# A change to a kernel

A Trainium2 kernel in raw Bass. Each change is traced through the code before it is run; then its result is given, and at the end why.

## The inputs

From the reference program:

~~~python
D_MODEL = 1024
BATCH = 1
SEQ = 512
DEPTH = 1
HEAD_DIM = 64
GRID_W = 64
NA_HEADS = 8
NA_KH = 8
NA_KW = 16
DIL_CONFIGS = ((128, 1), (512, 4), (2048, 16))
DIL_HEADS_PER_GROUP = 4
DIL_HEADS = DIL_HEADS_PER_GROUP * len(DIL_CONFIGS)
DIL_QBLOCK = 64
ROT_DIM = HEAD_DIM // 4
ROPE_THETA = 500000.0
D_FF = -(-8 * D_MODEL // (3 * 256)) * 256
EPS = 1e-6
NEG_INF = -1e30
WA = NA_HEADS * HEAD_DIM
WB = DIL_HEADS * HEAD_DIM
WB_OUT = DIL_HEADS_PER_GROUP * HEAD_DIM
W_IN = 3 * WA + 3 * WB + 2 * D_MODEL
f32 = jnp.float32
DEPTH_2 = 2
CTX_LEN = 256
N_MIXERS = 2
NORM_EPS = 1e-6
ATTN_HEADS = 16
ATTN_KV_HEADS = 4
HEAD_DIM_2 = D_MODEL // ATTN_HEADS
ATTN_GROUP = ATTN_HEADS // ATTN_KV_HEADS
Q_WIDTH = ATTN_HEADS * HEAD_DIM_2
KV_WIDTH = ATTN_KV_HEADS * HEAD_DIM_2
QKV_WIDTH = Q_WIDTH + 2 * KV_WIDTH
AXIS_DIM = HEAD_DIM_2 // 2
ROPE_THETA_2 = 10000.0
Q_BLOCK = 128
HGRN_WIDTH = D_MODEL
HGRN_EXPAND = 128
HGRN_HEADS = HGRN_WIDTH // HGRN_EXPAND
HGRN_DK = HGRN_EXPAND
def setup_inputs(seed=0):
    out = dict(first_inputs(seed))
    for name, value in second_inputs(seed + 1).items():
        if name != "x":
            out[name + "_2"] = value
    return out
def setup_inputs(seed=0):
    import zlib
    import numpy as np
    out = dict(_drawn_inputs(seed))
    spreads = {}
    factors = {'b_ada': 3.108,
     'g_norm1': 8.0,
     'g_norm2': 3.509,
     'b_gate': 8.0,
     'g_qa': 8.0,
     'g_ka': 8.0,
     'g_qb': 8.0,
     'g_kb': 8.0,
     'rpb': 8.0,
     'ctx_2': 4.189,
     'norm_mix_w_2': 3.746,
     'norm_ffn_w_2': 2.685,
     'attn_q_norm_2': 8.0,
     'attn_k_norm_2': 8.0,
     'hgrn_out_norm_2': 24.217}
    for name, (base, spread) in spreads.items():
        noise = np.random.default_rng([zlib.crc32(name.encode()), seed]).standard_normal(out[name].shape)
        drawn = base * np.exp(spread * noise) if base else spread * noise
        out[name] = __import__('jax').numpy.asarray(drawn.astype(out[name].dtype))
    for name, factor in factors.items():
        out[name] = (out[name] * factor).astype(out[name].dtype)
    return out
~~~

## The kernel

This version passes the check below. Parts that the changes do not touch are left out, as marked.

~~~python
from collections import namedtuple
from contextlib import ExitStack
import numpy as np
import concourse.bass as bass
from concourse import mybir
F32 = mybir.dt.float32
F32R = mybir.dt.float32r
BF16 = mybir.dt.bfloat16
U8 = mybir.dt.uint8
ALU = mybir.AluOpType
ACT = mybir.ActivationFunctionType
AX = mybir.AxisListType
NT = 512
NC = 256
TT = NT + NC
# ... lines 16 to 21 left out
FT = 22
# ... lines 23 to 73 left out
        lo = (i // b) % 2 == 0
# ... lines 75 to 80 left out
COLS = {}
# ... lines 82 to 85 left out
    COLS[_name] = (_n, _c)
    _n += _c
NCOLS = _n
def seg(a, n):
    return ((a, n),)
def ktiles(t0, n):
    return tuple(seg(128 * t, 128) for t in range(t0, t0 + n))
# ... lines 93 to 100 left out
class Cell:
    def __init__(self, ap, free=()):
        self.ap, self.rdy, self.free, self.busy = ap, [], list(free), False
class Ring:
    def __init__(self, aps, free=()):
        self.cells = [Cell(a, free) for a in aps]
        self.n = 0
    def peek(self):
        return self.cells[self.n % len(self.cells)]
    def next(self):
        c = self.cells[self.n % len(self.cells)]
        self.n += 1
        return c
class Unit:
    pass
# ... lines 116 to 121 stand in the diff
Dma = namedtuple("Dma", "queue dst src waits name")
Table = namedtuple("Table", "name")
Split = namedtuple("Split", "unit t_free")
Setup = namedtuple("Setup", "t_col")
Silu = namedtuple("Silu", "x t_in t_done")
Square = namedtuple("Square", "x out acc n t_x t_free t_acc first on t_add")
# ... lines 128 to 132 left out
Chunk = namedtuple("Chunk", "out terms first last waits t_done")
# ... lines 134 to 146 left out
Resid = namedtuple("Resid", "x src gate n t_mm t_gate t_x t_done")
# ... lines 148 to 150 left out
LowerB = namedtuple("LowerB", "t_in")
# ... lines 152 to 171 left out
Final = namedtuple("Final", "x gain r t_in t_done")
class Waiter:
    def __init__(self, eng, sems):
        self.eng, self.sems, self.seen = eng, sems, {}
    def wait_ge(self, *toks):
# ... lines 177 to 183 left out
def build_program(nc, t_in, out):
    plan = []
    count, last = {}, {}
    def put(step):
        plan.append(type(step)(*map(frozen, step)))
    def tick(name, n=1):
        count[name] = count.get(name, 0) + n
        last[name[0]] = (name, count[name])
        return (name, count[name])
    def all_now():
        return [last[e] for e in "pavg" if e in last]
    dma_names = []
    def dma(queue, dst, src, *waits, name=None):
        if name is None:
            name = f"d{len(dma_names)}"
        if name not in dma_names:
            dma_names.append(name)
        put(Dma(queue, dst, src, list(waits), name))
        return tick(name, 16)
    base = [16512]
    def place(name, shape, dt, at):
        return nc.alloc_sbuf_tensor_at(name, shape, dt, offset=at)
    def fixed(name, n, dt=F32, size=4):
        at = base[0]
        base[0] += (n * size + 31) // 32 * 32
        return place(name, [128, n], dt, at), at
    XL, _ = fixed("XL", 8 * NT)
    XC, XC_at = fixed("XC", 8 * NC)
    HLh, _ = fixed("HLh", 8 * NT, F32R)
    HLl, _ = fixed("HLl", 8 * NT, F32R)
# ... lines 214 to 219 left out
    CONST, _ = fixed("CONST", 640)
    COL, _ = fixed("COL", NCOLS)
    MOD1, _ = fixed("MOD1", 48)
    MOD2, _ = fixed("MOD2", 96)
    MOD3, _ = fixed("MOD3", 96)
# ... lines 225 to 230 stand in the diff
    MODS = (MOD1, MOD2, MOD3)
    PS = nc.alloc_psum_tensor("PS", [128, 8 * 512], F32)
    banks = [Cell(PS[:, 512 * i:512 * i + 512]) for i in range(8)]
    scores = Ring([PS[:, 0:768], PS[:, 1024:1792]])
    free_banks = [4, 5, 6, 7]
    def take():
        return banks[free_banks.pop(0)]
    def give(b, *tok):
        b.free = list(flat(tok))
        free_banks.append(banks.index(b))
    def claim(on):
        if on:
            for i in range(4):
                banks[i].free = scores.cells[i // 2].free
                free_banks.append(i)
        else:
            for i in range(4):
                free_banks.remove(i)
            for i, c in enumerate(scores.cells):
                c.free = banks[2 * i].free + banks[2 * i + 1].free
    def col(name, k=0):
        return COL[:, COLS[name][0] + k:COLS[name][0] + k + 1]
    units, adas = [], []
    hbm = [0]
    def getunit(src, rows, cols):
        u = Unit()
        u.key = (src, rows, cols)
        u.nk, u.n = len(rows), sum(n for _, n in cols)
        u.k, u.first_at, u.rel, u.rel_at = len(units), len(plan), None, None
        locate(u)
        shape = lambda t: t[:, 0:u.sz].rearrange("p (k n) -> p k n", k=u.nk)
        u.buf = RAW[u.k % NRAW][:, 0:u.sz]
        u.w, u.hi, u.lo = shape(RAW[u.k % NRAW]), shape(SHI[u.k % NSPL]), shape(SLO[u.k % NSPL])
        u.raw, u.tok = f"d_raw{u.k % NRAW}", ("g_lo", u.k + 1)
        u.t_raw = (u.raw, 16 * (u.k // NRAW + 1))
        units.append(u)
        return u
# ... lines 268 to 273 left out
        u.key, u.nk, u.n = (src, m), 1, USZ
        locate(u)
        u.buf, u.raw = cell.ap, cell.raw
        u.t_free, u.at = list(cell.free), cell.at
# ... lines 278 to 280 left out
    def release(u, tok):
        u.rel, u.rel_at = tok, len(plan)
    def with_splits(steps):
        at, p = [], 0
# ... lines 285 to 290 left out
        done, n = [], 0
        for i, st in enumerate(steps):
# ... lines 293 to 303 left out
    work = [0.0]
    def arena(specs, free, end=END):
        at, rings = AR, {}
        for name, (n, cols, dt, size) in specs.items():
# ... lines 308 to 317 left out
    def after(key):
        while key not in emitted:
            yield "wait"
# ... lines 321 to 324 left out
    def weave(*pairs):
        left = [[g, w, 0.0, False] for g, w in pairs]
        now = 0.0
        while left:
            known = len(emitted)
            for p in sorted(left, key=lambda q: q[2]):
                before = work[0]
                got = next(p[0], "end")
                if got == "wait":
# ... lines 334 to 342 left out
    def run(gen):
        for _ in gen:
            pass
    def main_with(bg, main, every):
        for i, _ in enumerate(main, 1):
            if i % every == 0:
                next(bg, None)
    def bgz(main, every=4):
        i = 0
        for got in main:
            if got == "wait":
# ... lines 354 to 360 left out
        for _ in range(n):
# ... lines 362 to 377 left out
    def ada_load(layer, m, cell=None):
# ... lines 379 to 389 left out
        cell.free, cell.at = [t], len(plan)
# ... lines 391 to 396 left out
    def mod(layer, part, k, ctxv=0):
        if layer == 0:
            return MOD1[:, 8 * part + k:8 * part + k + 1]
        j = 2 * (8 * part + k) + ctxv
        return MODS[layer][:, j:j + 1]
    def mtok(layer, m):
        while (layer, m) not in mod_tok:
            next(background[0])
        return mod_tok[(layer, m)]
    coef_n = [0]
    def coef(layer, part, g, ctxv=0):
        c0 = 8 * (coef_n[0] % 6)
        coef_n[0] += 1
        o = COEF[:, c0:c0 + 8]
        s = MOD1[:, 8 * part:8 * part + 8] if layer == 0 else MODS[layer][:, 16 * part + ctxv:16 * part + 16:2]
        t_mod = [mtok(layer, 8 * part + k) for k in range(8)]
        t = tick("v_coef")
        put(Coef(o, s, COL[:, COLS[g][0]:COLS[g][0] + 8], t_mod))
        return [o[:, k:k + 1] for k in range(8)], t
    def broadcast_c(rows, cells, wait):
        toks = []
        for row, c in zip(rows, cells):
            d = dma("act", c, t_in["k_crow"][row, :].partition_broadcast(128), wait)
# ... lines 420 to 423 left out
    def square(sq, k, x, t_x):
        a = sq.cell.ap[:, 0:sq.T]
        if k == 0:
            sq.tok = [tick("a_sq")]
            put(Square(x, a, a, sq.T, t_x, sq.cell.free, None, True, None, None))
            return
        s = sq.f.next()
        t_sq = tick("a_sq")
        on = "v" if k == 7 else "g"
        t_add = tick(on + "_sqadd")
        put(Square(x, s.ap[:, 0:sq.T], a, sq.T, t_x, s.free, [t_sq] + sq.tok, False, on, t_add))
        s.free = [t_add]
        sq.tok = [t_add]
    def rstd(sq):
        a = sq.cell.ap[:, 0:sq.T]
        b = take()
        work[0] += 4 * sq.T
        t_mm, t_ln, t_rs = tick("p_stat"), tick("a_ln"), tick("a_rs")
        put(Rstd(a, sq.T, b.ap[:, 0:sq.T], b.free, sq.tok, t_mm, t_ln, t_rs))
        give(b, t_ln)
        return sq.cell, t_rs
    def norm_tile(k, xs, rdy, T, rs, cf, t_cf, sh, t_sh, W, h, h_free):
        (r, t_r), s = rs, W["f"].next()
        t1, t2 = tick("v_nf"), tick("a_nhi")
        put(NormA(xs[k], cf, r.ap[:, 0:T], s.ap[:, 0:T], T, [t_r, t_cf, rdy[k]], s.free, t1, h[k][0], sh, t_sh, h_free, t2))
        r.free = [t1]
        return k, s.ap[:, 0:T], s, sh, t1, t2
    def norm_low(k, x, s, sh, t1, t2, W, h, h_rdy, h_free):
        t3 = tick("v_nlo")
# ... lines 453 to 467 stand in the diff
            for k in range(0, u.nk, 2):
                end = k + 2 >= u.nk
                terms = [(u.hi[:, j, c0:c0 + 128], u.lo[:, j, c0:c0 + 128], h[j][0], h[j][1], rdy[j])
                         for j in range(k, min(k + 2, u.nk))]
                work[0] += 3 * sum(h[j][0].shape[1] for j in range(k, min(k + 2, u.nk)))
                t = tick("p_mm") if end else None
                put(Chunk(o, terms, k == 0, end, [u.tok] + (t_free if k == 0 else []), t))
                if not end:
                    yield
            toks.append(t)
        return toks
    def accum(us_of, hid, parts, stats=()):
        m = 0
        while m < 8:
            ua, wide = us_of(128 * m)
            n = sum(u.nk for u in ua)
            for c in range(0, wide, 128):
                t_xs = []
                for c0, T, gate, X, x_rdy in parts:
                    b = take()
                    j = 0
                    for u in ua:
                        terms = [(u.hi[:, k, c:c + 128], u.lo[:, k, c:c + 128], hid[j + k].hi[:, c0:c0 + T],
                                  hid[j + k].lo[:, c0:c0 + T], hid[j + k].rdy) for k in range(u.nk)]
                        work[0] += 3 * T * u.nk
                        end = j + u.nk == n
# ... lines 494 to 496 left out
                    gc, t_g = gate(m)
# ... lines 498 to 512 left out
    def pipelined(jobs):
        tail = iter(())
        for job in jobs:
            while True:
                try:
                    got = next(job)
                except StopIteration as end:
                    new = end.value or iter(())
                    break
                if got == "wait":
                    yield next(tail, "wait")
                else:
                    next(tail, None)
                    yield
            yield from tail
            tail = new
        yield from tail
    def squared(src, t_mm, T, W):
        s = W["f"].next()
        t = tick("a_hsq")
        put(HSq(src, s.ap[:, 0:T], t_mm, s.free, t))
        return s, t
    def headnorm(sq, bank, src, t_mm, T, gain, W, dst, t_dfree, views=None):
        s, t1 = sq
        b2 = take()
        r = W["r"].next()
        work[0] += 4 * T
        t2, t3, t4, t5 = tick("p_head"), tick("a_hln"), tick("a_hrs"), tick("v_head")
# ... lines 541 to 543 left out
        s.free = [t2]
        give(b2, t3)
        r.free = [t5]
        give(bank, t5)
        return t5
    def roped(n, t_n, T, perm, W, dst, t_dfree, t_rope, dview=None, xview=None):
# ... lines 550 to 556 left out
        n.free = [t9]
        r2.free = [t9]
# ... lines 559 to 586 left out
    def attention(items, W, finish):
        st, exps, dgs = {}, {}, {}
# ... lines 589 to 667 left out
        for i in range(n + 4):
# ... lines 669 to 673 left out
            if read:
                done = normed(*s3(pairs[i - 3]))
# ... lines 676 to 691 left out
    def out_split(o, t_o, src, hi, lo, t_free):
        t1, t2 = tick("a_ohi"), tick("g_olo")
        put(OutSplit(src, hi, lo, t_o, t_free, t1, t2))
        o.free = [t1, t2]
# ... lines 696 to 701 stand in the diff
        items[0]["needs"] = needs
        items[-1]["scored"] = name + " scored"
        items[-1]["done"] = name + " done"
        return items
    d_col = dma("sp", COL[:, :], t_in["k_cols"])
# ... lines 707 to 713 left out
    xl = [XL[:, NT * k:NT * k + NT] for k in range(8)]
    xc = [XC[:, NC * k:NC * k + NC] for k in range(8)]
    xl_rdy, xc_rdy = [[d_xl] for _ in range(8)], [[] for _ in range(8)]
    hl = [(HLh[:, NT * k:NT * k + NT], HLl[:, NT * k:NT * k + NT]) for k in range(8)]
    hc = [(HCh[:, NC * k:NC * k + NC], HCl[:, NC * k:NC * k + NC]) for k in range(8)]
    hl_rdy, hc_rdy = [[] for _ in range(8)], [[] for _ in range(8)]
    eps, tiny = SMALL[:, 0:1], SMALL[:, 5:6]
    gq8, gqb8, gaq8 = SMALL[:, 2:3], SMALL[:, 3:4], SMALL[:, 4:5]
# ... lines 722 to 724 left out
    W = arena({"va": (1, 4 * 512, F32, 4), "qa": (4, 512, F32, 4), "vb": (1, 3 * 4 * 256, F32, 4),
               "qb": (6, 512, F32, 4), "mk": (1, 1536, F32, 4), "bi": (5, 384, F32, 4), "e": (4, 384, F32, 4),
               "f": (4, 512, F32, 4), "pt": (3, 768, F32, 4), "r": (2, 512, F32, 4), "o": (2, 128, F32, 4), "dg": (2, 128, F32, 4),
               "m": (8, 8, F32, 4)}, [])
# ... lines 729 to 741 left out
    st = Stats(NT, W)
# ... lines 743 to 751 left out
        u, toks = v_tiles.unit, []
# ... lines 753 to 763 left out
        late = None
# ... lines 765 to 777 left out
    toks = started()
    t_first = mod_tok[(0, 15)]
    for c in (W["va"].cells + W["qa"].cells + W["vb"].cells + W["qb"].cells + W["e"].cells):
        c.free = [t_first]
# ... lines 782 to 794 left out
        src = vscr.rearrange("(r c) n -> c r n", r=8)[16 * t:16 * t + 16, :, :]
        va_tok.append(dma("sp", va[:, t, :], src, vn_read, t_first))
    bg = ada(0, range(16, 48))
# ... lines 798 to 860 left out
        src = o.ap.rearrange("p (c r) -> p c r", r=8)
# ... lines 862 to 867 left out
        toks = []
# ... lines 869 to 942 left out
        t1 = tick("a_vcopy")
# ... lines 944 to 972 left out
    weave((attention(heads, W, first_out), 0.6), (bgz(pipelined(dense)), 1.0))
    def lat_part(gate):
# ... lines 975 to 981 stand in the diff
            for q in range(2):
                for off in (0, 8):
# ... lines 984 to 1018 left out
            yield
            if p:
# ... lines 1021 to 1029 stand in the diff
        def out_of(g):
            tiles = groups[g]
# ... lines 1032 to 1044 stand in the diff
                t1 = tick("a_silu")
                put(SiluF(b.ap[:, 0:T], f.ap[:, c0:c0 + T], t, f.free, t1))
# ... lines 1047 to 1056 stand in the diff
                put(Up(f.ap[:, c0:c0 + T], b.ap[:, 0:T], h.hi[:, c0:c0 + T], h.lo[:, c0:c0 + T], t, t1, t2,
                               h.free, t3, t4))
                give(b, t2)
                fr += [t3, t4]
# ... lines 1061 to 1072 stand in the diff
    claim(True)
    cbc[1] = cbc[2] = (cb, broadcast_c([1, 2], cb, blk))
# ... lines 1075 to 1122 stand in the diff
            t5 = headnorm(s1, b1, b1.ap, t1, NT, g, W, n.ap, n.free)
            yield
            r2 = headnorm(s2, b2, b2.ap[:, 0:NC], t2, NC, g, W, cell.ap[:, NT:TT], cell.free)
            yield
            yield
            cell.rdy = [roped(n, t5, NT, perm2, W, cell.ap[:, 0:NT], cell.free, d_rope2), r2]
            for _ in range(4):
                yield
            emitted.add(name)
        yield
        return tail()
    def lhs_cat(i, k):
# ... lines 1135 to 1137 left out
        return hc[k][0][:, 128 * j:128 * j + 128], hc[k][1][:, 128 * j:128 * j + 128], hc_rdy[k]
    v2 = W["v"].cells[0].ap.rearrange("p (t n) -> p t n", t=6)
    v2_tok = []
# ... lines 1141 to 1149 stand in the diff
        for kind, t, h in todo:
            c0 = 128 * t + (0 if kind == "l" else NT)
            k0, n = (0, TT) if kind == "l" else (NT, NC)
# ... lines 1153 to 1166 left out
        return res
    def make2(it, o, t_o):
        h, c0 = it["hs"], it["c0"]
# ... lines 1170 to 1182 stand in the diff
    for i in range(8):
        if i < 7:
            dense += [after(f"att {i - 1} scored")] if i > 0 else []
            dense += [qtile(i + 1)]
# ... lines 1187 to 1210 stand in the diff
               "R": (1, 2 * NT, F32, 4), "A": (1, NT, F32, 4), "kt": (1, TT, F32, 4), "S": (4, 128, F32, 4),
               "f": (1, NT, F32, 4), "r": (1, NT, F32, 4), "hh": (2, NT, F32R, 4), "hl": (2, NT, F32R, 4),
               "hm": (1, 7 * 128, U8, 1), "pe": (4, 8, F32, 4), "de": (4, 8, F32, 4)}, blk)
    hid = hids(W)
    vx = Cell(place("vx", [128, 6 * 256], F32, XC_at)[:, :], blk)
# ... lines 1216 to 1240 stand in the diff
        lnf = g.ap[:, d:TT + d]
        t_z = []
        for b, t, (c0, T, _, _) in zip(bs, toks, cat):
# ... lines 1244 to 1249 left out
        def tail():
            kc, xc_ = W["kk"].next(), W["xy"].next()
            t_f, t_kk, t_g, t_k = tick("v_f"), tick("v_kk"), tick("a_lng"), tick("a_lnk")
# ... lines 1253 to 1256 left out
            pend, dec = W["pe"].next(), W["de"].next()
# ... lines 1258 to 1265 left out
            emitted.add(f"gate {h} {d}")
            yield
# ... lines 1268 to 1277 stand in the diff
        give(bs[0], t)
        q.rdy = [t]
        H[("q", h)] = q
# ... lines 1281 to 1290 stand in the diff
        give(bs[0], t)
        t_s = tick("a_sigm", 3)
        put(Sigm(s.ap, [t], t_s[1] - 3))
        s.rdy = [t_s]
# ... lines 1295 to 1297 left out
    def hscan(h, O):
# ... lines 1299 to 1302 left out
        lats = ([0, 1, 2, 3], [3, 2, 1, 0])
        t_eke, t_eqe = {}, {}
        def keys(d):
            xcell, _, pend, _, t_pd = H[(h, d)]
# ... lines 1307 to 1310 left out
        def queries(d):
            xcell, _, pend, _, t_pd = H[(h, d)]
# ... lines 1313 to 1374 left out
        cells = [H[(h, d)][0] for d in range(2)]
        done = {}
# ... lines 1377 to 1426 left out
        R = W["R"].next()
        t = tick("g_diag")
        put(DiagK(R.ap[:, 0:NT], kf.ap[:, 0:NT], kb.ap[:, 0:NT], [kf.rdy, kb.rdy], R.free, t))
        kf.free = [kf.rdy, t]
        kb.free = [kb.rdy, t]
# ... lines 1432 to 1437 left out
        t1, t2 = tick("p_diag"), tick("a_diag")
        put(DiagQ(R.ap[:, 0:NT], q.ap, b.ap, At.ap, [t, q.rdy], b.free, t1, At.free, t2))
        R.free = [t1]
# ... lines 1441 to 1458 left out
        now = all_now()
# ... lines 1460 to 1501 left out
    def hwo(h0, stats=()):
        yield from after(f"head {h0 + 1}")
        yield from accum(lambda c0: ([getunit("hwo", ktiles(h0, 2), seg(c0, 512))], 512),
                         heads_out[h0:h0 + 2], [lat_part(gates(2, 2, 0))], stats)
        emitted.add(f"out of heads {h0}")
# ... lines 1507 to 1510 left out
        c.rdy = []
# ... lines 1512 to 1515 left out
    heads_out = [hid[h % 2] for h in range(6)] + [Hid(spare[0], spare[1], []), Hid(spare[2], spare[3], [])]
    dense = []
    for h in range(8):
        dense += [hgate(h, 0), hgate(h, 1), hq(h)]
        dense += [hv(h // 2)] if h % 2 == 0 else []
# ... lines 1521 to 1543 stand in the diff
        for n in [*count, "a_hi", "g_lo", *(f"d_raw{i}" for i in range(NRAW))]:
            S[n] = ctx.enter_context(nc.semaphore("s_" + n))
        block = ctx.enter_context(nc.Block())
        @block.sync
        def _(eng):
            sp = Waiter(eng, S)
            eng.dma_start(plan[0].dst, plan[0].src).then_inc(S[plan[0].name], 16)
            for _, x in load_order():
                if type(x) is Dma:
                    sp.wait_ge(x.waits)
                    eng.dma_start(x.dst, x.src).then_inc(S[x.name], 16)
                else:
                    sp.wait_ge(x.t_free)
                    src = t_in["k_w"][x.off:x.off + 128 * x.sz].rearrange("(p n) -> p n", p=128)
                    eng.dma_start(x.buf, src).then_inc(S[x.raw], 16)
            for n in dma_names:
                sp.wait_ge((n, count[n]))
        @block.scalar
        def _(eng):
# ... lines 1563 to 1572 left out
            def split(st):
                u = st.unit
                a.wait_ge(u.t_raw, st.t_free)
                eng.activation(u.hi, u.w, ACT.Copy).then_inc(S["a_hi"], 1)
# ... lines 1577 to 1584 left out
            def norm_a(st):
                a.wait_ge(st.t_done, st.t_bias, st.t_hfree)
                eng.activation(st.hi, st.out, ACT.Identity, bias=st.bias).then_inc(S["a_nhi"], 1)
# ... lines 1588 to 1615 left out
            def osplit(st):
                a.wait_ge(st.t_in, st.t_free)
                eng.activation(st.hi, st.src, ACT.Copy).then_inc(S["a_ohi"], 1)
            def gate(st):
                a.wait_ge(st.t_mm, st.t_free)
                eng.activation(st.out, st.src, ACT.Sigmoid, bias=st.bias).then_inc(S["a_gate"], 1)
            def gsum(st):
                a.wait_ge(st.t_add, st.t_free)
                eng.activation(st.hi, st.s1, ACT.Copy).then_inc(S["a_ghi"], 1)
# ... lines 1625 to 1627 left out
            def up(st):
                a.wait_ge(st.t_mul, st.t_free)
                eng.activation(st.hi, st.f, ACT.Copy).then_inc(S["a_uhi"], 1)
            def lowerb(st):
                a.wait_ge(("v_lb", 3))
                eng.activation(LB[:, 1:3, :], LB[:, 1:3, :], ACT.Exp).then_inc(S["a_lb"], 1)
# ... lines 1634 to 1645 left out
            def gate_x(st):
                a.wait_ge(st.t_end, st.t_dfree)
                eng.activation(st.dec[:, 0:6], st.pend[:, 0:6], ACT.Exp).then_inc(S["a_dec"], 1)
# ... lines 1649 to 1654 left out
            def scan_k(st):
                a.wait_ge(st.t_in, st.t_free)
                if st.back == 0:
                    for i in st.tiles:
                        at = slice(128 * i, 128 * i + 128)
                        eng.activation(st.ek[:, at], st.y[:, at], ACT.Exp, scale=-1.0,
                                       bias=st.pend[:, i:i + 1]).then_inc(S["a_eke"], 1)
                else:
                    eng.activation(st.ek[:, 128:TT], st.y[:, 128:TT], ACT.Exp).then_inc(S["a_eke"], 1)
            def scan_q(st):
# ... lines 1665 to 1667 left out
                else:
                    for i in range(4):
                        at = slice(128 * i, 128 * i + 128)
                        eng.activation(st.eq[:, at], st.x[:, at], ACT.Exp, scale=-1.0,
                                       bias=st.pend[:, i:i + 1]).then_inc(S["a_eqe"], 1)
# ... lines 1673 to 1691 left out
            def hout_c(st):
                a.wait_ge(st.t_in, st.t_free)
                eng.activation(st.hi, st.f, ACT.Copy).then_inc(S["a_ehi"], 1)
# ... lines 1695 to 1703 left out
        def _(eng):
# ... lines 1705 to 1709 left out
            def split(st):
                u = st.unit
                g.wait_ge(("a_hi", u.k + 1), st.t_free)
                eng.tensor_tensor(u.lo, u.w, u.hi.bitcast(F32), ALU.subtract).then_inc(S["g_lo"], 1)
# ... lines 1714 to 1726 left out
            def osplit(st):
                g.wait_ge(st.t_hi, st.t_in, st.t_free)
                eng.tensor_tensor(st.lo, st.src, st.hi.bitcast(F32), ALU.subtract).then_inc(S["g_olo"], 1)
# ... lines 1730 to 1750 left out
        def _(eng):
            v = Waiter(eng, S)
            def setup(st):
# ... lines 1754 to 1756 left out
                for o, c in ((gq8, "gqa"), (gqb8, "gqb"), (gaq8, "aq")):
                    eng.tensor_scalar(o, col(c), 0.125, None, ALU.mult).then_inc(S["v_g8"], 1)
# ... lines 1759 to 1840 left out
                eng.tensor_tensor(LB[:, 0, :], l0, l1, ALU.max).then_inc(S["v_lb"], 1)
                v.wait_ge(("v_lb", 1))
                eng.tensor_tensor(LB[:, 1, :], l0, LB[:, 0, :], ALU.subtract).then_inc(S["v_lb"], 1)
                eng.tensor_tensor(LB[:, 2, :], l1, LB[:, 0, :], ALU.subtract).then_inc(S["v_lb"], 1)
                v.wait_ge(("a_lb", 1))
                eng.tensor_tensor(LB[:, 3, :], LB[:, 1, :], LB[:, 2, :], ALU.add).then_inc(S["v_lb"], 1)
# ... lines 1847 to 1849 left out
                eng.tensor_tensor(LB[:, 1, :], LB[:, 1, :], LB[:, 3, :], ALU.mult).then_inc(S["v_lb"], 1)
                eng.tensor_tensor(LB[:, 2, :], LB[:, 2, :], LB[:, 3, :], ALU.mult).then_inc(S["v_lb"], 1)
                v.wait_ge(("v_lb", 7))
                eng.tensor_tensor(LB[:, 2, :], LB[:, 1, :], LB[:, 2, :], ALU.add).then_inc(S["v_lb"], 1)
                v.wait_ge(("v_lb", 8))
                eng.tensor_tensor(LB[:, 0, :], LB[:, 2, :], LB[:, 1, :], ALU.subtract).then_inc(S["v_lb"], 1)
                v.wait_ge(("v_lb", 9))
                eng.tensor_scalar(LB[:, 4, :], LB[:, 0, :], -1.0, 1.0, ALU.mult, ALU.add).then_inc(S["v_lb"], 1)
# ... lines 1858 to 2005 left out
    parts = {
        "b1": fm(x["b_ada"][0]),
        "b2": fm(x["ada_b_2"][0]), "b3": fm(x["ada_b_2"][1]), "g1": fm(x["g_norm1"][0]), "g2": fm(x["g_norm2"][0]),
        "bg": fm(x["b_gate"][0]), "gqa": h2(x["g_qa"][0]), "gka": h2(x["g_ka"][0]), "gqb": h2(x["g_qb"][0]),
        "gkb": h2(x["g_kb"][0]), "nm0": fm(x["norm_mix_w_2"][0]), "nm1": fm(x["norm_mix_w_2"][1]),
        "nf0": fm(x["norm_ffn_w_2"][0]), "nf1": fm(x["norm_ffn_w_2"][1]), "aq": h2(x["attn_q_norm_2"][0]),
# ... lines 2012 to 2021 left out
    parts = []
# ... lines 2023 to 2028 left out
SOURCES = {
# ... lines 2030 to 2038 left out
        name, layer = SOURCES[u.key[0]]
# ... lines 2040 to 2043 left out
        _, rows, cols = u.key
# ... lines 2045 to 2079 left out
~~~

## The check

Each version is built for the chip and then run in the instruction-level simulator with its race detector on. The run must end, and the outputs must be finite and agree with the reference within bounds. A version can fail by a data race, a semaphore race, a deadlock, NaN or inf, wrong values, a read of memory that it has not written, or a refusal by the build. The simulator fills memory that was never written with NaN and refuses most reads of bytes that still belong to an earlier tile. The race detector takes semaphore waits and drains, with what follows from them, as order. Queue order serves between TensorE's matmuls and transposes, except in the row-tile case below; on another engine it does not order a compute instruction's write after an earlier compute instruction's read, whatever the distance. It also counts as data races, when nothing orders them, two engines on one PSUM bank and 32-partition quadrant, reads included; two matmuls from different row tiles of one tiling mode into one bank and quadrant; and two Pool instructions in which different Q7 cores both read or both write the same 16 partitions, the cores being counted from each operand's start partition. A wait on an engine's compute instruction covers its earlier compute instructions. Most reads of SBUF or PSUM bytes last written under another tensor's name are refused, padding included.

## Change 1, to the kernel above

~~~diff
--- before.py
+++ after.py
@@ -116,6 +116,10 @@
 class Stats:
     def __init__(self, T, W):
         self.T, self.cell, self.f, self.tok = T, W["r"].next(), W["f"], []
+class Part:
+    def __init__(self, c0, T, x, x_rdy, h):
+        self.c0, self.T, self.x, self.x_rdy, self.h = c0, T, x, [list(t) for t in x_rdy], h
+        self.h_rdy = [[] for _ in x]
 class Hid:
     def __init__(self, hi, lo, free):
         self.hi, self.lo, self.rdy, self.free = hi, lo, [], list(free)
@@ -225,6 +229,7 @@
     COEF, _ = fixed("COEF", 48)
     SMALL, _ = fixed("SMALL", 16)
     ROPE, _ = fixed("ROPE", 1024)
+    LBS, _ = fixed("LBS", 40)
     AR = base[0]
     END = 229344
     ident, ones, bones, perm1, perm2 = (CONST[:, 128 * k:128 * k + 128] for k in range(5))
@@ -453,15 +458,6 @@
         put(NormB(x, sh, h[k][0], h[k][1], t1, t2, h_free, t3))
         s.free = [t2, t3]
         h_rdy[k] = [t2, t3]
-    def norm(xs, rdy, st, cf, t_cf, shift, W, h, h_rdy, h_free):
-        rs = rstd(st)
-        late = None
-        for k in range(9):
-            if k < 8:
-                now = norm_tile(k, xs, rdy, st.T, rs, cf[k], t_cf, *shift(k), W, h, h_free)
-            if late:
-                norm_low(*late, W, h, h_rdy, h_free)
-            late = now
     def proj(u, c0, parts):
         toks = []
         for o, h, rdy, t_free in parts:
@@ -696,6 +692,104 @@
         return [t1, t2]
     def gates(layer, part, ctxv=0):
         return lambda m: (mod(layer, part, m, ctxv), mtok(layer, 8 * part + m))
+    def halves(W):
+        out = {}
+        for name in "rf":
+            cells = [Cell(c.ap[:, a:a + 256], c.free) for c in W[name].cells for a in range(0, c.ap.shape[1] - 255, 256)]
+            out[name] = Ring([])
+            out[name].cells = cells
+        return out
+    ready = {}
+    def projected(src, cols, srcs):
+        if (src, cols) in ready:
+            return ready.pop((src, cols))
+        u = getunit(src, ktiles(0, 8), cols)
+        bs = [take() for _ in srcs]
+        toks = yield from proj(u, 0, [(b.ap[:, 0:T], hh, rdy, b.free) for b, (c0, T, hh, rdy) in zip(bs, srcs)])
+        release(u, toks[-1])
+        return bs, toks
+    def sums(us, wide, hid, part, gate, st, last):
+        for m in range(8):
+            u, c = us[128 * m // wide], 128 * m % wide
+            b = take()
+            terms = [(u.hi[:, k, c:c + 128], u.lo[:, k, c:c + 128], hid[k].hi[:, part.c0:part.c0 + part.T],
+                      hid[k].lo[:, part.c0:part.c0 + part.T], hid[k].rdy) for k in range(u.nk)]
+            work[0] += 3 * part.T * u.nk
+            t = tick("p_mm")
+            put(Chunk(b.ap[:, 0:part.T], terms, True, True, [u.tok] + b.free, t))
+            gc, t_g = gate(m)
+            t2 = tick("v_res")
+            put(Resid(part.x[m], b.ap[:, 0:part.T], gc, part.T, t, t_g, part.x_rdy[m], t2))
+            part.x_rdy[m] = [t2]
+            give(b, t2)
+            if last and c + 128 == wide:
+                release(u, t)
+            square(st, m, part.x[m], [t2])
+            yield
+        if last:
+            for h in hid:
+                h.free = [t]
+    def normed_part(part, st, cf, t_cf, shift, W, hfree):
+        rs = rstd(st)
+        yield
+        late = None
+        for k in range(9):
+            if k < 8:
+                now = norm_tile(k, part.x, part.x_rdy, part.T, rs, cf[k], t_cf, *shift(k), W, part.h, hfree)
+            if late:
+                norm_low(*late, W, part.h, part.h_rdy, hfree)
+            late = now
+            yield
+    def turnover(us, wide, hid, accs, others, norm_of, keys, wait):
+        side = [norm_of(p, st) for p, st in others]
+        def beside():
+            while side:
+                if next(side[0], "end") != "end":
+                    return
+                side.pop(0)
+        for n, (part, gate, st) in enumerate(accs):
+            for i, _ in enumerate(sums(us, wide, hid, part, gate, st, n == len(accs) - 1)):
+                if i >= wait:
+                    beside()
+            side.append(norm_of(part, st))
+        parts = [p for p, _ in others] + [p for p, _, _ in accs]
+        tiles = []
+        for src, cols, ctx in keys:
+            u = getunit(src, ktiles(0, 8), cols)
+            tiles.append((u, take(), take() if ctx else None))
+        done = {}
+        for part in parts:
+            for group in (tiles[0:2], tiles[2:3]):
+                for k in range(8):
+                    while side and not part.h_rdy[k]:
+                        beside()
+                    for u, bl, bc in group:
+                        b = bl if part.c0 < NT else bc
+                        if b is None:
+                            continue
+                        at = part.c0 % NT
+                        t = tick("p_mm") if k == 7 else None
+                        put(Chunk(b.ap[:, at:at + part.T], [(u.hi[:, k, 0:128], u.lo[:, k, 0:128], *part.h[k], part.h_rdy[k])],
+                                  k == 0, k == 7, [u.tok] + (b.free if k == 0 else []), t))
+                        work[0] += 3 * part.T
+                        if t:
+                            done[(u.k, part.c0 >= NT)] = t
+                            if part is parts[-1]:
+                                release(u, t)
+                    beside()
+        while side:
+            beside()
+        for (src, cols, ctx), (u, bl, bc) in zip(keys, tiles):
+            ready[(src, cols)] = ([bl, bc], [done[(u.k, False)], done[(u.k, True)]]) if ctx else ([bl], [done[(u.k, False)]])
+    def lat_halves():
+        cut = lambda ts, a: [t[:, a:a + 256] for t in ts]
+        return [Part(a, 256, cut(xl, a), xl_rdy, [(h[:, a:a + 256], l[:, a:a + 256]) for h, l in hl]) for a in (0, 256)]
+    def joined(lats, ctx=None):
+        for k in range(8):
+            xl_rdy[k] = lats[0].x_rdy[k] + lats[1].x_rdy[k]
+            hl_rdy[k] = lats[0].h_rdy[k] + lats[1].h_rdy[k]
+            if ctx:
+                xc_rdy[k], hc_rdy[k] = ctx.x_rdy[k], ctx.h_rdy[k]
     def hids(W):
         return [Hid(a.ap, b.ap, a.free) for a, b in zip(W["hh"].cells, W["hl"].cells)]
     def marked(items, needs, name):
@@ -975,7 +1069,7 @@
         return (0, NT, gate, xl, xl_rdy)
     def ctx_part(gate):
         return (NT, NC, gate, xc, xc_rdy)
-    def merge(W, hid, stats):
+    def merge(W, hid):
         for p in range(4):
             hs = [hid[(2 * p + q) % len(hid)] for q in range(2)]
             sgs = {}
@@ -1021,9 +1115,7 @@
                 yield from accum(lambda c0, p=p: ([getunit("w_o", ktiles(2 * (p - 1), 2), seg(c0, 512))], 512),
                                  prev, [lat_part(gates(0, 2))])
             prev = hs
-        yield from accum(lambda c0: ([getunit("w_o", ktiles(6, 2), seg(c0, 512))], 512),
-                         prev, [lat_part(gates(0, 2))], stats)
-    def ffn(W, hid, li, srcs, accs, stats):
+    def ffn(W, hid, li, srcs, accs):
         done = 0
         groups = [list(range(4 * g, min(4 * g + 4, FT))) for g in range(6)]
         pend = []
@@ -1032,13 +1124,10 @@
             def us(c0):
                 wide = USZ // len(tiles)
                 return [getunit(f"ffo{li}", ktiles(tiles[0], len(tiles)), seg(c0, wide))], wide
-            return accum(us, [hid[i % len(hid)] for i in tiles], accs, stats if g == 5 else ())
+            return accum(us, [hid[i % len(hid)] for i in tiles], accs)
         for i in range(FT):
             h = hid[i % len(hid)]
-            u = getunit(f"ffi{li}", ktiles(0, 8), seg(128 * i, 128))
-            bs = [take() for _ in srcs]
-            ts_ = yield from proj(u, 0, [(b.ap[:, 0:T], hh, rdy, b.free) for b, (c0, T, hh, rdy) in zip(bs, srcs)])
-            release(u, ts_[-1])
+            bs, ts_ = yield from projected(f"ffi{li}", seg(128 * i, 128), srcs)
             f = W["f"].next()
             tf = []
             for b, t, (c0, T, _, _) in zip(bs, ts_, srcs):
@@ -1047,10 +1136,7 @@
                 give(b, t1)
                 tf.append(t1)
             yield
-            u = getunit(f"ffi{li}", ktiles(0, 8), seg(2816 + 128 * i, 128))
-            bs = [take() for _ in srcs]
-            ts_ = yield from proj(u, 0, [(b.ap[:, 0:T], hh, rdy, b.free) for b, (c0, T, hh, rdy) in zip(bs, srcs)])
-            release(u, ts_[-1])
+            bs, ts_ = yield from projected(f"ffi{li}", seg(2816 + 128 * i, 128), srcs)
             rdy_, fr = [], []
             for b, t, t1, (c0, T, _, _) in zip(bs, ts_, tf, srcs):
                 t2, t3, t4 = tick("v_up"), tick("a_uhi"), tick("v_ulo")
@@ -1061,12 +1147,16 @@
             f.free = fr
             h.rdy = fr
             yield
-            if pend:
+            if pend and i != FT - 2:
                 yield from out_of(pend.pop())
-            if i == groups[done][-1]:
+            if i in groups[done] and i == groups[done][-1] and done < 5:
                 pend.append(done)
                 done += 1
-        yield from out_of(pend.pop())
+    def ffn_end(hid, li):
+        return ([getunit(f"ffo{li}", ktiles(FT - 2, 2), seg(c0, 512)) for c0 in (0, 512)], 512,
+                [hid[i % len(hid)] for i in (FT - 2, FT - 1)])
+    def ffn_first(li, ctx):
+        return [(f"ffi{li}", seg(c, 128), ctx) for c in (0, 2816, 128)]
     blk = all_now()
     W = arena({"hh": (6, 512, F32R, 4), "hl": (6, 512, F32R, 4), "f": (4, 512, F32, 4), "r": (2, 512, F32, 4)}, blk, c_at)
     hid = hids(W)
@@ -1075,48 +1165,61 @@
     cdump.free = blk
     bg = chain(ada(1, range(48)), ada(2, range(48)))
     background[0] = bg
-    st = Stats(NT, W)
-    main_with(bg, merge(W, hid, [st]), 8)
+    main_with(bg, merge(W, hid), 8)
     put(Table("natural_log_exp_and_others"))
     obu = all_now()
     d_xc = dma("act", XC[:, :].rearrange("p (k n) -> p k n", k=8), t_in["ctxT"].rearrange("(k p) n -> p k n", p=128), obu)
-    xc_rdy = [[d_xc] for _ in range(8)]
+    xc_rdy[:] = [[d_xc] for _ in range(8)]
     d_rope2 = dma("act", ROPE[:, :], t_in["k_rope"][1], obu)
+    cf, t_cf = coef(0, 4, "g2")
+    H2, lats = halves(W), lat_halves()
+    turnover([getunit("w_o", ktiles(6, 2), seg(c0, 512)) for c0 in (0, 512)], 512, hid[0:2],
+             [(p, gates(0, 2), Stats(256, H2)) for p in lats], [],
+             lambda p, st: normed_part(p, st, cf, t_cf, lambda k: (mod(0, 3, k), mtok(0, 24 + k)), H2, obu),
+             ffn_first(0, False), 2)
+    joined(lats)
+    for c in W["f"].cells + W["r"].cells:
+        c.free = all_now()
+    main_with(bg, ffn(W, hid, 0, [(0, NT, hl, hl_rdy)], [lat_part(gates(0, 5))]), 9)
+    put(Table("natural_log_exp_and_others"))
+    LB = LBS[:, :].rearrange("p (a k) -> p a k", a=5)
+    l0, l1 = (COL[:, COLS[n][0]:COLS[n][0] + 8] for n in ("lb0", "lb1"))
+    t_lb = [tick("v_lb", 10)]
+    tick("a_lb")
+    put(LowerB(d_col))
+    kcols = (seg(1024, 128), seg(1152, 128))
+    qcols = lambda i: tuple((64 * (8 * (i // 4) + i % 4 + d), 64) for d in (0, 4))
     hfree = all_now()
-    cf, t_cf = coef(0, 4, "g2")
-    norm(xl, xl_rdy, st, cf, t_cf, lambda k: (mod(0, 3, k), mtok(0, 24 + k)), W, hl, hl_rdy, hfree)
-    st = Stats(NT, W)
-    main_with(bg, ffn(W, hid, 0, [(0, NT, hl, hl_rdy)], [lat_part(gates(0, 5))], [st]), 9)
-    stc = Stats(NC, W)
+    H2, lats = halves(W), lat_halves()
+    ctx = Part(NT, NC, xc, xc_rdy, hc)
+    stc = Stats(NC, H2)
     for k in range(8):
         square(stc, k, xc[k], [d_xc])
-    put(Table("natural_log_exp_and_others"))
-    hfree = all_now()
-    cf, t_cf = coef(1, 1, "nm0", 0)
-    norm(xl, xl_rdy, st, cf, t_cf, lambda k: (mod(1, 0, k, 0), mtok(1, k)), W, hl, hl_rdy, hfree)
-    cf, t_cf = coef(1, 1, "nm0", 1)
-    norm(xc, xc_rdy, stc, cf, t_cf, lambda k: (mod(1, 0, k, 1), mtok(1, k)), W, hc, hc_rdy, hfree)
-    claim(False)
+    cfl, cfc = coef(1, 1, "nm0", 0), coef(1, 1, "nm0", 1)
+    turnover(*ffn_end(hid, 0), [(p, gates(0, 5), Stats(256, H2)) for p in lats], [(ctx, stc)],
+             lambda p, st: normed_part(p, st, *(cfc if p is ctx else cfl),
+                                       lambda k: (mod(1, 0, k, int(p is ctx)), mtok(1, k)), H2, hfree),
+             [("qkv", c, True) for c in (*kcols, qcols(0))], 2)
+    joined(lats, ctx)
     blk = all_now()
     W = arena({"f": (4, 512, F32, 4), "r": (2, 512, F32, 4), "hh": (2, TT, F32R, 4), "hl": (2, TT, F32R, 4),
                "q": (2, TT, F32, 4), "k": (2, TT, F32, 4), "v": (1, 6 * 256, F32, 4), "e": (4, TT, F32, 4),
                "pt": (2, 2 * TT, F32, 4), "o": (2, 128, F32, 4), "dg": (2, 128, F32, 4), "m": (8, 8, F32, 4)}, blk, c_at)
     hid = hids(W)
     cat = [(0, NT, hl, hl_rdy), (NT, NC, hc, hc_rdy)]
-    def proj2(u, cat):
-        bs = [take() for _ in cat]
-        toks = yield from proj(u, 0, [(b.ap[:, 0:T], hh, rdy, b.free) for b, (c0, T, hh, rdy) in zip(bs, cat)])
-        release(u, toks[-1])
-        return bs, toks
     def qk2(cell, cols, g, name):
-        u = getunit("qkv", ktiles(0, 8), cols)
-        b1 = take()
-        t1, = yield from proj(u, 0, [(b1.ap, hl, hl_rdy, b1.free)])
-        s1 = squared(b1.ap, t1, NT, W)
-        yield
-        b2 = take()
-        t2, = yield from proj(u, 0, [(b2.ap[:, 0:NC], hc, hc_rdy, b2.free)])
-        release(u, t2)
+        if ("qkv", cols) in ready:
+            (b1, b2), (t1, t2) = ready.pop(("qkv", cols))
+            s1 = squared(b1.ap, t1, NT, W)
+        else:
+            u = getunit("qkv", ktiles(0, 8), cols)
+            b1 = take()
+            t1, = yield from proj(u, 0, [(b1.ap, hl, hl_rdy, b1.free)])
+            s1 = squared(b1.ap, t1, NT, W)
+            yield
+            b2 = take()
+            t2, = yield from proj(u, 0, [(b2.ap[:, 0:NC], hc, hc_rdy, b2.free)])
+            release(u, t2)
         s2 = squared(b2.ap[:, 0:NC], t2, NC, W)
         def tail():
             n = W["f"].next()
@@ -1141,9 +1244,8 @@
     kcells = W["k"].cells
     qcell = {}
     def qtile(i):
-        top = 8 * (i // 4) + i % 4
         qcell[i] = W["q"].next()
-        return (yield from qk2(qcell[i], ((64 * top, 64), (64 * (top + 4), 64)), gaq8, f"q2 {i}"))
+        return (yield from qk2(qcell[i], qcols(i), gaq8, f"q2 {i}"))
     def att_items(i, hslot):
         res = []
         todo = [(*tile, h) for tile in (("l", 0), ("c", 0), ("l", 1), ("l", 2), ("c", 1), ("l", 3)) for h in range(2)]
@@ -1170,13 +1272,12 @@
         if c0 == 0:
             h.rdy = []
         h.rdy += out_split(o, t_o, o.ap, h.hi[:, c0:c0 + 128], h.lo[:, c0:c0 + 128], h.free)
-    def out2(i, hs, stats=()):
-        top = 8 * (i // 4) + i % 4
-        rows = ((64 * top, 64), (64 * (top + 4), 64))
-        return accum(lambda c0: ([getunit("awo", (rows,), seg(c0, 512))], 512),
-                     [hs], [lat_part(gates(1, 2, 0)), ctx_part(gates(1, 2, 1))], stats)
-    run(pipelined([qk2(kcells[0], seg(1024, 128), col("ak"), "k2 0"), qk2(kcells[1], seg(1152, 128), col("ak"), "k2 1"),
+    def out2(i, hs):
+        return accum(lambda c0: ([getunit("awo", (qcols(i),), seg(c0, 512))], 512),
+                     [hs], [lat_part(gates(1, 2, 0)), ctx_part(gates(1, 2, 1))])
+    run(pipelined([qk2(kcells[0], kcols[0], col("ak"), "k2 0"), qk2(kcells[1], kcols[1], col("ak"), "k2 1"),
                    qtile(0), vproj("qkv", 1280, 6, lhs_cat, lambda i: v2[:, i, :], v2_tok, blk)]))
+    claim(False)
     heads, dense = [], []
     for i in range(8):
         heads += marked(att_items(i, hid[i % 2]), [f"q2 {i}"] + [f"out2 {i - 2}"] * (i > 1), f"att {i}")
@@ -1187,24 +1288,27 @@
         if i > 0:
             dense += [after(f"att {i - 1} done"), out2(i - 1, hid[(i - 1) % 2]), note(f"out2 {i - 1}")]
     weave((attention(heads, W, make2), 1.25), (pipelined(dense), 1.0))
-    st, stc = Stats(NT, W), Stats(NC, W)
-    run(out2(7, hid[7 % 2], [st, stc]))
     claim(True)
+    RS = ROPE[:, 0:TT]
     hfree = all_now()
-    cf, t_cf = coef(1, 4, "nf0", 0)
-    norm(xl, xl_rdy, st, cf, t_cf, lambda k: (mod(1, 3, k, 0), mtok(1, 24 + k)), W, hl, hl_rdy, hfree)
-    cf, t_cf = coef(1, 4, "nf0", 1)
-    norm(xc, xc_rdy, stc, cf, t_cf, lambda k: (mod(1, 3, k, 1), mtok(1, 24 + k)), W, hc, hc_rdy, hfree)
+    d_rs = dma("act", RS, t_in["k_reset"], hfree)
+    def with_ctx(us, layer, part, norm_part, gain, at, keys, wait):
+        H2, lats = halves(W), lat_halves()
+        ctx = Part(NT, NC, xc, xc_rdy, hc)
+        cfl, cfc = (coef(at, norm_part + 1, gain, v) for v in (0, 1))
+        turnover(*us, [(p, gates(layer, part, int(p is ctx)), Stats(256, H2)) for p in (ctx, *lats)], [],
+                 lambda p, st: normed_part(p, st, *(cfc if p is ctx else cfl),
+                                           lambda k: (mod(at, norm_part, k, int(p is ctx)), mtok(at, 8 * norm_part + k)),
+                                           H2, hfree), keys, wait)
+        joined(lats, ctx)
+    with_ctx(([getunit("awo", (qcols(7),), seg(0, 1024))], 1024, [hid[7 % 2]]), 1, 2, 3, "nf0", 1, ffn_first(1, True), 4)
     W = arena({"hh": (6, TT, F32R, 4), "hl": (6, TT, F32R, 4), "f": (4, TT, F32, 4), "r": (2, 512, F32, 4)}, all_now(), c_at)
     hid = hids(W)
-    st, stc = Stats(NT, W), Stats(NC, W)
-    main_with(bg, ffn(W, hid, 1, cat, [lat_part(gates(1, 5, 0)), ctx_part(gates(1, 5, 1))], [st, stc]), 6)
+    main_with(bg, ffn(W, hid, 1, cat, [lat_part(gates(1, 5, 0)), ctx_part(gates(1, 5, 1))]), 6)
     put(Table("natural_log_exp_and_others"))
     hfree = all_now()
-    cf, t_cf = coef(2, 1, "nm1", 0)
-    norm(xl, xl_rdy, st, cf, t_cf, lambda k: (mod(2, 0, k, 0), mtok(2, k)), W, hl, hl_rdy, hfree)
-    cf, t_cf = coef(2, 1, "nm1", 1)
-    norm(xc, xc_rdy, stc, cf, t_cf, lambda k: (mod(2, 0, k, 1), mtok(2, k)), W, hc, hc_rdy, hfree)
+    with_ctx(ffn_end(hid, 1), 1, 5, 0, "nm1", 2,
+             [("hin", seg(c, 128), ctx) for c, ctx in ((2048, True), (3072, True), (0, False))], 2)
     blk = all_now()
     W = arena({"v": (1, 6 * 256, F32, 4), "xy": (4, 2 * TT, F32, 4), "kk": (2, TT, F32, 4), "q": (2, NT, F32, 4),
                "sg": (2, NT, F32, 4), "t": (2, TT + 1, F32, 4), "ek": (1, TT, F32, 4), "eq": (1, NT, F32, 4),
@@ -1216,25 +1320,17 @@
     vcell = [W["v"].cells[0], vx]
     W["R"] = Ring([W["R"].cells[0].ap, *(t[:, :] for t in ADA)], blk)
     HM = W["hm"].cells[0].ap.rearrange("p (l n) -> p l n", l=7)
-    RS = ROPE[:, 0:TT]
     c = W["xy"].cells[3]
     t_hm = tick("v_hmask")
     put(HMask(W["hm"].cells[0].ap, c.ap[:, 0:896], dma("act", c.ap[:, 0:896], t_in["k_hmask"], blk), t_hm))
     c.free = [t_hm]
-    d_rs = dma("act", RS, t_in["k_reset"], blk)
-    LB = COEF[:, 0:40].rearrange("p (a k) -> p a k", a=5)
-    l0, l1 = (COL[:, COLS[n][0]:COLS[n][0] + 8] for n in ("lb0", "lb1"))
-    t_lb = [tick("v_lb", 10)]
-    tick("a_lb")
-    put(LowerB(blk))
     H = {}
     def parts_of(c):
         return c.ap[:, TT:2 * TT], c.ap[:, 0:TT]
     def hgate(h, d):
-        u = getunit("hin", ktiles(0, 8), seg(2048 + 1024 * d + 128 * h, 128))
         if h > 1:
             yield from after(f"levels {h - 2}")
-        bs, toks = yield from proj2(u, cat)
+        bs, toks = yield from projected("hin", seg(2048 + 1024 * d + 128 * h, 128), cat)
         if h > 0:
             yield from after(f"diag {h - 1}")
         a, g = W["t"].next(), W["t"].next()
@@ -1268,10 +1364,9 @@
         yield
         return tail()
     def hq(h):
-        u = getunit("hin", ktiles(0, 8), seg(128 * h, 128))
         if h > 1:
             yield from after(f"levels {h - 2}")
-        bs, toks = yield from proj2(u, cat[:1])
+        bs, toks = yield from projected("hin", seg(128 * h, 128), cat[:1])
         q = W["q"].next()
         t = tick("a_qcopy")
         put(QCopy(q.ap, bs[0].ap, toks[0], q.free, t))
@@ -1281,10 +1376,9 @@
         emitted.add(f"q {h} of the mixer")
         yield
     def hg(h):
-        u = getunit("hin", ktiles(0, 8), seg(1024 + 128 * h, 128))
         if h > 1:
             yield from after(f"head {h - 2}")
-        bs, toks = yield from proj2(u, cat[:1])
+        bs, toks = yield from projected("hin", seg(1024 + 128 * h, 128), cat[:1])
         s = W["sg"].next()
         t = tick("v_zmax")
         put(ZMax(s.ap, bs[0].ap, toks[0], s.free, t))
@@ -1521,23 +1615,30 @@
         dense += [hg(h)] + ([hwo(h - 3)] if h in (3, 5) else [])
     dense += [hwo(4)]
     weave((pipelined([hhead(h) for h in range(8)]), 0.36), (pipelined(dense), 1.0))
-    W = {"f": W["R"], "r": W["r"]}
-    st = Stats(NT, W)
-    run(hwo(6, [st]))
+    put(Table("natural_log_exp_and_others"))
     hfree = all_now()
+    H2, lats = halves({"f": W["R"], "r": W["r"]}), lat_halves()
     cf, t_cf = coef(2, 4, "nf1", 0)
-    norm(xl, xl_rdy, st, cf, [t_cf, t_lb], lambda k: (mod(2, 3, k, 0), mtok(2, 24 + k)), W, hl, hl_rdy, hfree)
+    turnover([getunit("hwo", ktiles(6, 2), seg(c0, 512)) for c0 in (0, 512)], 512, heads_out[6:8],
+             [(p, gates(2, 2, 0), Stats(256, H2)) for p in lats], [],
+             lambda p, st: normed_part(p, st, cf, t_cf, lambda k: (mod(2, 3, k, 0), mtok(2, 24 + k)), H2, hfree),
+             ffn_first(2, False), 2)
+    joined(lats)
     W = arena({"hh": (6, NT, F32R, 4), "hl": (6, NT, F32R, 4), "f": (4, NT, F32, 4), "r": (2, 512, F32, 4)}, all_now())
     hid = hids(W)
-    st = Stats(NT, W)
-    run(ffn(W, hid, 2, cat[:1], [lat_part(gates(2, 5, 0))], [st]))
+    run(ffn(W, hid, 2, cat[:1], [lat_part(gates(2, 5, 0))]))
     put(Table("natural_log_exp_and_others"))
-    r, t_r = rstd(st)
+    H2, lats = halves(W), lat_halves()
     outv = out.rearrange("(k p) n -> k p n", p=128)
-    for k in range(8):
-        t = tick("v_out")
-        put(Final(xl[k], col("fn", k), r.ap, [t_r, xl_rdy[k]], t))
-        dma("sp", outv[k], xl[k], t)
+    def final_part(part, st):
+        r, t_r = rstd(st)
+        yield
+        for k in range(8):
+            t = tick("v_out")
+            put(Final(part.x[k], col("fn", k), r.ap, [t_r, part.x_rdy[k]], t))
+            dma("sp", outv[k][:, part.c0:part.c0 + part.T], part.x[k], t)
+            yield
+    turnover(*ffn_end(hid, 2), [(p, gates(2, 5, 0), Stats(256, H2)) for p in lats], [], final_part, [], 2)
     steps = with_splits(plan)
     with ExitStack() as ctx:
         S = {}
~~~

### Trace

1. Hunks in order.
 - `Part`: new column slice of a residual stream with its own token lists.
 - `LBS`: 40 fixed columns, 160 bytes, so `AR` moves up.
 - `norm` removed.
 - `halves`, `ready`, `projected`, `sums`, `normed_part`, `turnover`, `lat_halves`, `joined` added: they touch XL, XC, HL, HC, rings "r" and "f", PSUM banks, and units.
 - `merge` and `ffn` lose their last output group; `ffn` uses `projected`.
 - Main sequence: six turnovers; `claim(False)` moves after the k/q/v projections; `LowerB` moves before the layer-1 attention; the `RS` load moves before the last attention output.
 - `hgate`, `hq`, `hg`: `getunit` moves inside `projected`.
 - Output: 16 half stores instead of 8.

2. Does `merge` leave the right tiles for the first turnover? At p=3, `hs` is `hid[6 % 6]`, `hid[7 % 6]`, which is `hid[0:2]`, the operand passed. The units `ktiles(6, 2)` with two 512-column segments match the removed accum. In `sums`, m=0 gives `us[0]`, c=0; m=3 gives c=384 and 384+128==512, so `us[0]` is released on the last part; m=4 gives `us[1]`, c=0; m=7 releases `us[1]`. With `wide` 1024 only m=7 releases. Each unit is released once.

3. Which groups does `ffn` emit? `done` reaches 4 at i=15, and at i=19 `pend` gets 4 and `done` becomes 5. At i=20 the output is skipped, at i=21 `out_of(4)` runs, and `done < 5` keeps group 5 out. `ffn_end` takes `hid[20 % 6]`=`hid[2]` and `hid[3]`. `hid[3]` last held tile 15, whose group 3 went out at i=16, before the write at i=21. Group 4 sits in hid 4, 5, 0, 1, which tiles 20 and 21 do not touch. The 22 tiles are each summed once.

4. Do the `ready` keys match? `ffn_first` gives columns 0, 2816, 128; `ffn` asks for 0, 2816 at i=0 and 128 at i=1. `qcols(0)` is ((0,64),(256,64)), the old rows with top=0. The mixer asks for 2048, 3072 and 0, which are stored, the third with one bank because `hq` passes `cat[:1]`. Nothing is left unpopped. The final turnover has no keys.

5. Two halves of one PSUM bank: does the second group damage the first? For one unit, lat0 runs k=0..7 into columns 0:256, and only then does lat1 start at `at`=256 with `k == 0` as its start flag. The Trainium skill's PSUM page says a first matmul clears written bits over the whole bank, not the data, and warns against two groups open at once. The first is closed here; units interleaved in a group use different banks. lat0's sums stay readable. Readers wait on `done[(u.k, False)]`, overwritten by lat1's tick, later on the in-order PE queue, so no engine reads the bank while PE writes it.

6. Bank supply. Turnover with context holds 6 banks; `rstd` takes one and gives it back in the same call: 7 of 8. `sums` takes and gives within a trip, before the tiles are taken. This needs the wide claim during the layer-1 attention entry, and that is why `claim(False)` moved. Afterwards, `run(pipelined(...))` drains every tail; `headnorm` gives the projection banks. `free_banks.remove(i)` for 0..3 then finds them, as far as the printed lines show, and the score cells take over those banks' tokens. A bank held by a suspended `ada` would matter, but its lines are left out. At the mixer 5 banks are held and 3 are free until `hgate` and `hq` give them.

7. Rings under `halves`. A 512-wide "r" ring of 2 gives 4 cells of 256, and at most three `Stats` are made. The mixer's "r" has one 512 cell, giving 2 cells for two `Stats`. "f" gives 8 cells, or 12 from the 768-wide ring; the mixer's R cell of 1024 alone gives 4. Each inherits the whole cell's `free`. `norm_tile` takes a cell and its `free` is only set by `norm_low` one trip of the norm later; between them at most four squares and the next `norm_tile` take cells, fewer than the ring holds, so no cell comes round early. After the first turnover the parents get `c.free = all_now()`; elsewhere a new arena follows with a later `all_now()`, and at the end nothing does. The parents are not reused stale.

8. Does the norm of lat0 overwrite H while something reads it? `hfree` or `obu` is taken after the last projection from HL or HC has its PE tick, and the following `sums` read only `hid`. In the mixer end, `heads_out[6:8]` sit in `spare`, whose definition is left out; the overlap of lat0's norm with lat1's sums would be unsafe if `spare` lay inside HL, and the printed lines do not show that.

9. Residual hazards. `Resid` on lat1 writes columns 256:512 while lat0 columns are normalised, so bytes are disjoint. The next `Resid` on the same half waits a matmul that waits `h_rdy` = [a_nhi, v_nlo]; a_nhi waits v_nf, which waits the rstd, which waits all squares. Earlier reads of x on Vector and Scalar are therefore ordered by tokens, not by queue. `Final` in place waits `t_r`, which follows the squares.

10. COEF slots and `LBS`. The printed coef calls now use slots without LB on top of them, so dropping `t_lb` from the last norm is right: it guarded the old overlap in COEF. `LBS` is first written by `LowerB` (LB[:,0], then 1 and 2), Scalar waits `v_lb` 3 and Vector `a_lb` 1; ten ticks agree with the code. Its inputs are in COL, waited by `d_col`. `natural_log_exp_and_others` is loaded just before the Exp.

11. RS in ROPE. The load waits `all_now()` after the attention weave, past every rope read; `out2(7)`'s work uses no rope. vx over XC is first written after `blk`, later than the last XC norm read.

12. Termination of `turnover`. `others` are normed first and `parts` puts them first. `while side and not part.h_rdy[k]` advances until `norm_low` fills the entry. `final_part` never fills it, and the loop then ends when `side` empties. `side.append` follows all eight squares, so `rstd` sees a full `sq.tok`. Every step waits only on steps placed earlier, apart from splits.

13. Splits and space. Three tile units live together until the last part; this needs at least three split slots, and `NSPL` is left out. The 160 bytes of `LBS` and the 8 additional DMA semaphores cannot be totalled, since `NRAW`, `NCOLS` and the name count are left out. Nothing printed contradicts them.

14. Output: `outv[k][:, c0:c0+256]` from `part.x[k]`, both 128×256, covers 0:512 in two stores, each waiting its own `v_out`, and the queue end waits each name.

15. Weighing: no fault is found in the printed lines. The riskiest new access is lat0's norm writing HL beside lat1's sums; it is closed by `hfree = all_now()` standing before the turnover and `sums` reading only `hid`. The remaining doubt is split slots, space, semaphores and `spare`. The forecast is a pass.

Verdict before the run: it passes the check (chance of passing: 73 in 100).

### Result

The version failed with a data race.

~~~text
RaceCondition: Single-core race (core 0)
READ(f_77_171) without proper synchronization with prior op WRITE(f_77_171) which is Activation instruction #575, but this READ is only synchronized with Activation instructions through #571.
Prior Instruction I-2741 : ACT Activation out=[dt.float32@f_77_171_set:[[512, 128], [1, 256]]] in=[dt.float32@PS_set+3584:[[4096, 128], [1, 256]], 0, 1, 0] func=ActivationFunctionType.Square  update:S[s_a_hsq]++1
Current Instruction I-17814 :  PE Matmult wait:S[s_a_hsq]>=23 out=[dt.float32@PS_set:[[4096, 128], [1, 512]]] in=[dt.float32@f_77_171_set:[[512, 128], [1, 512]], dt.float32@CONST_66_set+256:[[640, 128], [1, 128]]] start_tensor_calc=True stop_tensor_calc=True tile_size=(128, 128) tile_position=(0, 0)  update:S[s_p_head]++1
~~~

## Trying a fix

PE waits for a_hsq 23 and reads 512 columns of f_77_171, but a 256-column Square, Activation #575, may overwrite them. The ready branch of `qk2` has none of the yields of `proj`, so `pipelined` leaves the previous tail behind. Number the four "f" cells 0 to 3. Key 0 takes 0, 1; key 1 takes 2, 3; key 0's tail takes 0 for `n`; q 0 takes 1 and 2. Cell 2 holds key 1's square, whose `headnorm` has not yet set `free`. The previous tail must pass both headnorms before the squares, so two yields belong after `ready.pop`. `hgate` likely repeats the slip: with ready tiles, `hgate(0, 1)` retakes both "t" cells before the first tail has been placed; the removed projections gave six yields, which are restored for head 0.

~~~diff
--- before.py
+++ after.py
@@ -1211,4 +1211,6 @@
         if ("qkv", cols) in ready:
             (b1, b2), (t1, t2) = ready.pop(("qkv", cols))
+            yield
+            yield
             s1 = squared(b1.ap, t1, NT, W)
         else:
@@ -1334,4 +1336,7 @@
         if h > 0:
             yield from after(f"diag {h - 1}")
+        if h == 0:
+            for _ in range(6):
+                yield
         a, g = W["t"].next(), W["t"].next()
         lnf = g.ap[:, d:TT + d]
~~~

Key 1 now takes cells 3 and 0 after key 0's tail has taken 2 and freed 0 and 1; q 0 takes 2 and 3 after key 1's tail freed 3 and after key 0's rope freed 2. Every reuse then waits for its last reader. The gate tails advance as they did before the change. No space, semaphore or tick count changes. The remaining risk is a later fault in the halves, the rings or left-out lines that this race hid. Chance of passing: 77 in 100.

The patched version read memory that it had not written, or went out of bounds.

~~~text
RuntimeError: Attempt to read data for sbuf tensor cb0_75 (id: 32) accessed memory that's potentially conflicting with
  - hh_150_244 (line 209, 
~~~

### A second try, on top of the first

The first fault is gone, and another that it hid now shows: cb0_75 is read where hh_150_244 lies. The rest of the message is cut. Cell 2 of the attention "f" ring is f_77, so that arena starts at 75; 33 and 18 cells on, the mixer arena starts at 126, and its 24 cells before "hh" give 150. That arena is placed without `c_at`, so it covers `cb`. Its reader is likely `ada`, pulled by `mtok` from `gates(2, 5, 0)` in the last `ffn`. Background steps come only from `main_with`; the change took the last output groups out of `merge` and `ffn`, and `turnover` steps nothing, so `bg` is unfinished. A repair must place every remaining `ada` step before the mixer arena and before "R" takes `ADA`. Directly after the layer-1 `main_with` no turnover holds banks and `cb` is intact.

~~~diff
--- before.py
+++ after.py
@@ -1308,4 +1308,5 @@
     hid = hids(W)
     main_with(bg, ffn(W, hid, 1, cat, [lat_part(gates(1, 5, 0)), ctx_part(gates(1, 5, 1))]), 6)
+    run(bg)
     put(Table("natural_log_exp_and_others"))
     hfree = all_now()
~~~

`run(bg)` exhausts both `ada` chains, so every later `mtok` finds its entry and no `ada` step reads `cb` or writes `ADA` after the mixer's `blk`. All eight banks are free there, and the later `all_now()` covers the added ticks. No semaphore or space is added. The left-out body of `ada` is the small risk; a later fault in the rest of the last `ffn` or the last turnover, not reached so far, is the larger one. Chance of passing: 80 in 100.

The patched version passed the check.

The run confirms that both reported faults are gone; the patched version was not run on a chip. Together the two patches cure both. `run(bg)` gives up placing the remaining `ada` steps beside later work; the six yields in `hgate` rest on left-out lines and no run tested them alone. "Background steps come only from `main_with`" is false: `mtok` and likely `bgz` advance them too. So "`turnover` steps nothing" is false as well: its gates call `mtok`, which steps `bg` when an entry is missing. "The gate tails advance as they did before the change" does not hold for the tail of `hgate(0, 1)`: it runs beside `hq(0)`, whose ready tile still skips the three yields of its projection. "must pass both headnorms" is too strong: on the printed lines, one yield gives safe reuse.

## Why change 1 failed

The first rule comes from the code: a ring cell's `free` protects a buffer only once its last reader has been placed and has set it. `squared` takes the cell, and only `headnorm` sets `s.free = [t2]`. Before the change, the yields inside `proj` let `pipelined` advance the earlier tail in time. A chip would be harmed: the Trainium skill's architecture page says that engines are synchronised only through semaphores, so the matmul can sum another head's squares.

The second rule concerns lifetime. Memory under a fixed buffer may be handed to an arena only after every step that reads or writes what the buffer then holds has been placed, and the arena's first writes must be ordered after those steps. A generator that is advanced by other work's trips has no fixed end, so shortening that work can carry its reads past the handover. Before the change, the longer `merge` and `ffn` drove it further; that this finished it before the mixer arena is only likely, since the body of `ada` is left out.

The trace in hindsight. No step visited the ready branch of `qk2`. Step 4 matched the keys of `ready` and stopped. Step 7 counted "f" cells only under `halves`, without following the new arena's ring through `squared`. Step 6 noted that the run "drains every tail" but not in which order jobs and tails take cells.

The assumption left unchecked was that skipping the projection changes only the matmuls. In the `else` branch, `proj` yields three times (k = 0, 2, 4) before the first square, and that spacing protected the same lines in the passing kernel. Replaying the `next()` calls on four cells would have shown the collision before the run. Step 15 therefore ranked the wrong access as riskiest.

The second fault was missed too. Steps 1 and 3 followed the output groups out of `merge` and `ffn`, and step 6 thought of a suspended `ada` only as a holder of a bank. Nothing asked whether `bg` still ended before the mixer arena, which is placed without `c_at`, took its memory.

To carry over. When a change skips work inside a generator that `pipelined` interleaves with an earlier tail, recount the lost yields and replay the ring's `next()` calls, checking that each reused cell's `free` was set by its last reader first. Recount as well the trips that drive a background generator, and check that it ends before its buffers are handed on.
